# Two-layer trunk with retention and pooling mixer, convolution, gated FFNs, norms

A Trainium2 kernel in Tile, and a series of changes to it. Each change is traced through the code, then its result is given.

The kernel keeps a 1024 x 512 activation `X` in SBUF and updates it through a mixer, a gated FFN, a convolution module and a second gated FFN that ends in the final norm. Weights stream in the order of `plan`: `start_load` brings a chunk into a `wr` slot by DMA, and `split_load` cuts it into a high and a low float32r part in `wh` and `wl`, with two slots per tag. Most products are three float32r matmuls (`mm3`) into PSUM tiles of the pools `pmm` and `paux`, which ScalarE and VectorE then evacuate. The scheduler orders tiles and slots by their accesses. Inside `tc.manual_schedule` in `conv`, the listed engines (PE, DVE, Activation, SP) keep the order in which the code is written.

## The inputs

The reference program's inputs, by name, type and shape:

~~~text
x: float32 [1, 512, 1024]
positions: int32 [1, 512]
mixer_norm_g: float32 [2, 1024]
ffn_norm_g: float32 [2, 1024]
final_norm_g: float32 [1024]
ret_w_in: float32 [1, 1024, 2560]
ret_norm_g: float32 [1, 512]
pool_w: float32 [1, 4, 128, 128]
pool_scale: float32 [1, 512]
mix_w_out: float32 [1, 1024, 1024]
conv_w_pw1: float32 [1, 1024, 2048]
conv_b_pw1: float32 [1, 2048]
conv_w_dw: float32 [1, 31, 1024]
conv_b_dw: float32 [1, 1024]
conv_ln_g: float32 [1, 1024]
conv_ln_b: float32 [1, 1024]
conv_w_pw2: float32 [1, 1024, 1024]
conv_b_pw2: float32 [1, 1024]
ffn_w_gate: float32 [2, 1024, 2816]
ffn_w_up: float32 [2, 1024, 2816]
ffn_w_down: float32 [2, 2816, 1024]
~~~

## The kernel

This version passes the check below.

~~~python
from contextlib import ExitStack
import numpy as np
import concourse.bass as bass
import concourse.tile as tile
from concourse import mybir
from concourse._compat import with_exitstack
F32 = mybir.dt.float32
F32R = mybir.dt.float32r
I32 = mybir.dt.int32
AF = mybir.ActivationFunctionType
ALU = mybir.AluOpType
PSUM = bass.MemoryType.PSUM
P = 128
D = 1024
S = 512
KT = D // P
NT = S // P
H = 4
DFF = 2816
FT = DFF // P
FH = FT // 2
CW = 31
EPS = 1e-6
CHUNK = 2048
AHEAD = 1
WARM = 10
FULL = slice(0, S)
NDVE = 2
HALVES = (slice(0, S // 2), slice(S // 2, S))
_VEC = {}
_at = 0
for _n, _c in (("mix_g", 16), ("ffn_g", 16), ("fin_g", 8), ("ret_g", 4), ("pool_s", 4),
               ("b_pw1", 16), ("b_dw", 8), ("ln_g", 8), ("ln_b", 8), ("b_pw2", 8), ("dw", 256), ("dwc", CW * NDVE)):
    _VEC[_n] = (_at, _c)
    _at += _c
NVEC = _at
_CON = {}
_at = 0
for _n, _c in (("ident", 128), ("mask32", 32), ("invf", 1), ("ones", 1), ("invc", 64)):
    _CON[_n] = (_at, _c)
    _at += _c
NCON = _at
TWO_PI = 6.283185307179586476925286766559
S1 = 2048.0
MAGIC = 12582912.0
def _parts(bits, n):
    num = 0x6487ED5110B4611A62633145C06E0E68
    den = 1 << 124
    out = []
    from fractions import Fraction
    rest = Fraction(num, den)
    for _ in range(n):
        e = 0
        while rest >= Fraction(2) ** (e + 1):
            e += 1
        while rest < Fraction(2) ** e:
            e -= 1
        unit = Fraction(2) ** (e - bits + 1)
        part = (rest // unit) * unit
        out.append(float(part))
        rest -= part
        if rest == 0:
            break
    return out
@with_exitstack
def trunk(ctx: ExitStack, tc: tile.TileContext, a: dict):
    nc = tc.nc
    const = ctx.enter_context(tc.tile_pool(name="const", bufs=1))
    res = ctx.enter_context(tc.tile_pool(name="res", bufs=1))
    wp = ctx.enter_context(tc.tile_pool(name="wp", bufs=AHEAD + 1))
    xp = ctx.enter_context(tc.tile_pool(name="xp", bufs=1))
    wk = ctx.enter_context(tc.tile_pool(name="wk", bufs=2))
    sm = ctx.enter_context(tc.tile_pool(name="sm", bufs=2))
    pmm = ctx.enter_context(tc.tile_pool(name="pmm", bufs=3, space=PSUM))
    paux = ctx.enter_context(tc.tile_pool(name="paux", bufs=2, space=PSUM))
    vec = const.tile([P, NVEC], F32, name="vec")
    con = const.tile([P, NCON], F32, name="con")
    vg = const.tile([P, KT], F32, name="vg")
    def V(name, i=0, n=1):
        o, _ = _VEC[name]
        return vec[:, o + i:o + i + n]
    def C(name, i=0, n=None):
        o, w = _CON[name]
        return con[:, o + i:o + i + (w if n is None else n)]
    warm = sm.tile([P, 1], F32, tag="warm", name="warm", bufs=1)
    nc.vector.memset(warm, 0.0)
    nc.scalar.activation(warm, warm, AF.Identity)
    nc.sync.dma_start(vg, a["vec"][:, :KT])
    ident = C("ident")
    ones = C("ones")
    zero = wk.tile([P, S], mybir.dt.bfloat16, tag="act", name="zero")
    nc.vector.memset(zero, 0.0)
    idle = paux.tile([P, S], F32, tag="aux", name="ps_idle")
    for _ in range(WARM):
        nc.tensor.matmul(idle, lhsT=zero[:, :P], rhs=zero, start=True, stop=True)
    plan = []
    for name, n, kt, c in (("w_qk", 4, 8, 256), ("w_u", 2, 8, 256), ("w_v", 2, 4, 512),
                           ("w_g", 2, 4, 512), ("w_o", 4, 8, 256)):
        plan += [(name, i, kt, c) for i in range(n)]
    for layer in range(2):
        if layer:
            plan += [("w_pw1", i, 8, 256) for i in range(8)]
            plan += [("w_pw2", i, 8, 256) for i in range(4)]
        for half in range(2):
            plan += [(f"w_gu{layer}", half * FH + i, 8, 256) for i in range(FH)]
            plan += [(f"w_dn{layer}", half * 8 + i, FH, 128) for i in range(8)]
    ready = {}
    state = {"started": 0, "next": 0, "used": 0}
    raws = {}
    def start_load():
        i = state["started"]
        if i >= len(plan):
            return
        state["started"] += 1
        name, j, kt, c = plan[i]
        raw = wp.tile([P, CHUNK], F32, tag="wr", name=f"wr{i}", bufs=AHEAD + 1)
        if i == 0:
            for k in range(KT):
                s = slice(k * c, (k + 1) * c)
                nc.sync.dma_start(X[:, k, :], xT[k])
                nc.sync.dma_start(raw[:, s], a[name][j][:, s])
            nc.sync.dma_start(con, a["con"])
        else:
            pieces = 4 if i == 1 else 1
            step = kt * c // pieces
            for k in range(pieces):
                s = slice(k * step, (k + 1) * step)
                nc.sync.dma_start(raw[:, s], a[name][j][:, s])
        raws[i] = raw
    def split_load(pieces=1, apart=False):
        i = state["next"]
        if i >= len(plan):
            return
        if i not in raws:
            start_load()
        state["next"] += 1
        name, j, kt, c = plan[i]
        n = kt * c
        raw = raws.pop(i)
        wh = wp.tile([P, CHUNK], F32R, tag="wh", name=f"wh{i}")
        wl = wp.tile([P, CHUNK], F32R, tag="wl", name=f"wl{i}")
        ready[(name, j)] = (wh[:, :n].rearrange("p (k c) -> p k c", c=c),
                            wl[:, :n].rearrange("p (k c) -> p k c", c=c))
        pieces = KT if i == 0 else 4 if i == 1 else pieces
        step = n // pieces
        for k in range(pieces):
            s = slice(k * step, (k + 1) * step)
            nc.scalar.copy(wh[:, s], raw[:, s])
            if apart:
                yield
            nc.vector.tensor_tensor(wl[:, s], raw[:, s], wh[:, s].bitcast(F32), ALU.subtract)
            if i == 0:
                norm_input(k, vg[:, k:k + 1], None, xin)
            yield
    def chunk(name, j, ahead=AHEAD):
        i = state["used"]
        assert plan[i][:2] == (name, j), (plan[i], name, j)
        state["used"] += 1
        while state["next"] <= min(i + ahead, len(plan) - 1):
            for _ in split_load():
                pass
        return ready.pop((name, j))
    def mm3(out, wh, wl, xh, xl, start, stop):
        nc.tensor.matmul(out, lhsT=wh, rhs=xh, start=start, stop=False)
        nc.tensor.matmul(out, lhsT=wh, rhs=xl, start=False, stop=False)
        nc.tensor.matmul(out, lhsT=wl, rhs=xh, start=False, stop=stop)
    def feature_major(ps, wh, wl, xh, xl, cols=FULL, between={}, ks=range(KT)):
        for k in ks:
            if k in between:
                between[k]()
            for i in range(2):
                c = slice(i * P, (i + 1) * P)
                mm3(ps[:, i, cols], wh[:, k, c], wl[:, k, c], xh[k][:, cols], xl[k][:, cols], k == 0, k == KT - 1)
    def split_scaled(h, l, src, scale):
        nc.scalar.activation(h, src, AF.Identity, scale=scale)
        nc.vector.scalar_tensor_tensor(l, src, scale, h.bitcast(F32), ALU.mult, ALU.subtract)
    def split(h, l, src):
        nc.scalar.copy(h, src)
        nc.vector.tensor_tensor(l, src, h.bitcast(F32), ALU.subtract)
    X = res.tile([P, KT, S], F32, name="X")
    xT = a["xT"].rearrange("(k p) s -> k p s", p=P)
    xin = None
    xgh = [None] * KT
    xgl = [None] * KT
    def norm_input(k, gain, acc, pool=None):
        pool = pool or xp
        xgh[k] = pool.tile([P, S], F32R, tag=f"xgh{k}", name=f"xgh{k}")
        xgl[k] = pool.tile([P, S], F32R, tag=f"xgl{k}", name=f"xgl{k}")
        split_scaled(xgh[k], xgl[k], X[:, k, :], gain)
        if acc is not None:
            square(k, acc)
    def square(k, acc):
        if k == 0:
            nc.scalar.activation(acc, X[:, 0, :], AF.Square)
        else:
            sq = wk.tile([P, S], F32, tag="sq", name=f"sq{k}")
            nc.scalar.activation(sq, X[:, k, :], AF.Square)
            nc.vector.tensor_tensor(acc, acc, sq, ALU.add)
    def rsqrt(v, n, tag):
        y = sm.tile([P, n], F32, tag=f"rs_y{tag}", name="rs_y")
        t = sm.tile([P, n], F32, tag=f"rs_t{tag}", name="rs_t")
        hv = sm.tile([P, n], F32, tag=f"rs_h{tag}", name="rs_h")
        half = sm.tile([P, n], I32, tag=f"rs_i{tag}", name="rs_i")
        nc.vector.tensor_single_scalar(half, v.bitcast(I32), 1, ALU.logical_shift_right)
        nc.vector.tensor_scalar(y.bitcast(I32), half, -1.0, float(0x5F3759DF), ALU.mult, ALU.add)
        nc.vector.tensor_scalar_mul(hv, v, -0.5)
        for _ in range(3):
            nc.vector.tensor_tensor(t, y, y, ALU.mult)
            nc.vector.tensor_tensor(t, t, hv, ALU.mult)
            nc.vector.scalar_tensor_tensor(y, t, 1.5, y, ALU.add, ALU.mult)
        return y
    def token_sums(acc, cols=FULL):
        ps = paux.tile([P, S], F32, tag="aux", name="ps_ms")
        n = (cols.stop - cols.start) // P
        for t in range(n):
            at = cols.start + t * P
            nc.tensor.matmul(ps[:, t:t + 1], lhsT=acc[:, at:at + P], rhs=ones, start=True, stop=True)
        return ps[:, :n]
    def spread(v, name, out=None):
        n = v.shape[1]
        ps = paux.tile([P, S], F32, tag="aux", name=f"ps_{name}")
        for t in range(n):
            nc.tensor.matmul(ps[:, t * P:(t + 1) * P], lhsT=v[:, t:t + 1].to_broadcast([P, P]),
                             rhs=ident, start=True, stop=True)
        if out is None:
            out = wk.tile([P, n * P], F32, tag=f"bc_{name}", name=f"bc_{name}", bufs=1)
        nc.scalar.copy(out, ps[:, :n * P])
        return out
    def inv_rms(acc):
        v = sm.tile([P, NT], F32, tag="ms", name="ms")
        nc.vector.tensor_scalar(v, token_sums(acc), 1.0 / D, EPS, ALU.mult, ALU.add)
        return rsqrt(v, NT, "a4")
    def new_acc():
        return wk.tile([P, S], F32, tag="acc", name="acc", bufs=1)
    def pair(name):
        return pmm.tile([P, 2, S], F32, tag="mm", name=name)
    def add_residual(j, ps, gain=None, acc=None, bias=None):
        xx = X[:, 2 * j:2 * j + 2, :]
        if bias is None:
            nc.vector.tensor_tensor(xx, ps, xx, ALU.add)
        else:
            for i in range(2):
                nc.vector.scalar_tensor_tensor(X[:, 2 * j + i, :], ps[:, i, :], bias(2 * j + i),
                                               X[:, 2 * j + i, :], ALU.add, ALU.add)
        if acc is not None:
            for i in range(2):
                k = 2 * j + i
                if gain is not None:
                    norm_input(k, gain(k), acc)
                else:
                    square(k, acc)
    def both(ap):
        return ap.unsqueeze(1).to_broadcast([P, 2, S])
    def mixer():
        nonlocal xin
        with ExitStack() as m:
            mx = m.enter_context(tc.tile_pool(name="mx", bufs=1, reuse_waits="tile"))
            xin = mx
            acc = new_acc()
            wh0, wl0 = chunk("w_qk", 0)
            HP, HS = P // 2, S // 2
            posi = mx.tile([P, HS], I32, tag="u", name="posi")
            for i in range(2):
                nc.sync.dma_start(posi[i * HP:(i + 1) * HP], a["pos"][i * HS:(i + 1) * HS].partition_broadcast(HP))
            nc.sync.dma_start(vec, a["vec"])
            qk = [xp.tile([P, S], F32, tag=f"xgh{i}", name=f"qk{i}") for i in range(8)]
            pss = [pair("ps_qk0")]
            feature_major(pss[0], wh0, wl0, xgh, xgl)
            for k in range(KT):
                square(k, acc)
            rtok = inv_rms(acc)
            pss.append(pair("ps_qk1"))
            row = {}
            feature_major(pss[1], *chunk("w_qk", 1), xgh, xgl,
                          between={5: lambda: row.update(rb=spread(rtok, "rms"))})
            rb = row["rb"]
            ang = mx.tile([P, HS], F32, tag="win", name="ang", bufs=2)
            kq = mx.tile([P, HS], F32, tag="win", name="kq", bufs=2)
            cosr = mx.tile([P, S], F32, name="cosr")
            sinr = mx.tile([P, S], F32, name="sinr")
            nc.vector.tensor_copy(ang, posi)
            nc.vector.tensor_scalar_mul(ang, ang, C("invf"))
            for scale, bits, n in ((S1, 5, 10), (1.0, 12, 4)):
                nc.vector.tensor_scalar(kq, ang, 1.0 / (TWO_PI * scale), MAGIC, ALU.mult, ALU.add)
                nc.vector.tensor_scalar_sub(kq, kq, MAGIC)
                for c in _parts(bits, n):
                    nc.vector.scalar_tensor_tensor(ang, kq, -c * scale, ang, ALU.mult, ALU.add)
            nc.vector.tensor_scalar(ang, ang, 3.1415925, -3.1415925, ALU.min, ALU.max)
            nc.scalar.activation(kq, ang, AF.Abs)
            nc.vector.tensor_scalar(kq, kq, -1.0, TWO_PI / 4, ALU.mult, ALU.add)
            for src in range(2):
                ps_, ts_ = slice(src * HP, (src + 1) * HP), slice(src * HS, (src + 1) * HS)
                for dst in range(2):
                    pd = slice(dst * HP, (dst + 1) * HP)
                    nc.scalar.activation(cosr[pd, ts_], kq[ps_], AF.Sin)
                    nc.scalar.activation(sinr[pd, ts_], ang[ps_], AF.Sin, scale=2.0 * dst - 1.0)
            nc.vector.tensor_tensor(cosr, cosr, rb, ALU.mult)
            nc.vector.tensor_tensor(sinr, sinr, rb, ALU.mult)
            for j in range(4):
                if j > 1:
                    pss.append(pair(f"ps_qk{j}"))
                    feature_major(pss[j], *chunk("w_qk", j), xgh, xgl)
                for i in range(2):
                    q = qk[2 * j + i]
                    b = wk.tile([P, S], F32, tag="act", name="rot")
                    nc.scalar.copy(b[:HP], pss[j][HP:, i, :])
                    nc.scalar.copy(b[HP:], pss[j][:HP, i, :])
                    nc.vector.tensor_tensor(q, pss[j][:, i, :], cosr, ALU.mult)
                    nc.vector.tensor_tensor(b, b, sinr, ALU.mult)
                    nc.vector.tensor_tensor(q, q, b, ALU.add)
            dec = mx.tile([P, H, S], F32, name="dec")
            nc.sync.dma_start(dec, a["dec"].rearrange("h p s -> p h s"))
            pw = wk.tile([P, 4, P], F32, tag="gu", name="pw")
            pwh = mx.tile([P, 4, P], F32R, name="pwh")
            pwl = mx.tile([P, 4, P], F32R, name="pwl")
            nc.sync.dma_start(pw, a["pool_w"].rearrange("g c d -> c g d"))
            split(pwh, pwl, pw)
            mh = [None] * KT
            ml = [None] * KT
            for g in range(4):
                mh[4 + g] = mx.tile([P, S], F32R, name=f"mh{4 + g}")
                ml[4 + g] = mx.tile([P, S], F32R, name=f"ml{4 + g}")
            def pool_group(gi, ps):
                w = (2, 4, 8, 16)[gi]
                u = mx.tile([P, 16 + S], F32, tag="u", name="u")
                nc.vector.memset(u[:, :16], 0.0)
                nc.vector.tensor_tensor(u[:, 16:], ps, rb, ALU.mult)
                cur, d = u, 1
                while d < w:
                    nxt = mx.tile([P, 16 + S], F32, tag="win", name="win", bufs=2)
                    first = 16 - (w - 2 * d)
                    nc.vector.tensor_tensor(nxt[:, first:], cur[:, first:], cur[:, first - d:16 + S - d], ALU.add)
                    cur, d = nxt, 2 * d
                y = wk.tile([P, S], F32, tag="act", name="y")
                nc.vector.tensor_tensor(y[:, :16], cur[:, 16:32], C("invc", gi * 16, 16), ALU.mult)
                nc.vector.tensor_tensor(y[:, :16], y[:, :16], u[:, 16:32], ALU.subtract)
                nc.vector.scalar_tensor_tensor(y[:, 16:], cur[:, 32:], 1.0 / w, u[:, 32:], ALU.mult, ALU.subtract)
                yh = mx.tile([P, S], F32R, tag="yh", name="yh")
                yl = mx.tile([P, S], F32R, tag="yl", name="yl")
                split(yh, yl, y)
                po = paux.tile([P, S], F32, tag="aux", name=f"ps_p{gi}")
                mm3(po, pwh[:, gi, :], pwl[:, gi, :], yh, yl, True, True)
                split_scaled(mh[4 + gi], ml[4 + gi], po, V("pool_s", gi))
            for j in range(2):
                wh, wl = chunk("w_u", j)
                ps = pair(f"ps_u{j}")
                feature_major(ps, wh, wl, xgh, xgl)
                for i in range(2):
                    pool_group(2 * j + i, ps[:, i, :])
            def token_major(name, evac):
                pss = [pair(f"ps_{name}{i}") for i in range(2)]
                for j in range(2):
                    wh, wl = chunk(f"w_{name}", j)
                    for t2 in range(2):
                        for k in range(4):
                            kk = 4 * j + k
                            for t in range(2):
                                o = pss[t2][:, t, :]
                                ts = slice((2 * t2 + t) * P, (2 * t2 + t + 1) * P)
                                first, last = kk == 0, kk == KT - 1
                                nc.tensor.matmul(o, lhsT=xgh[kk][:, ts], rhs=wh[:, k, :], start=first, stop=False)
                                nc.tensor.matmul(o, lhsT=xgh[kk][:, ts], rhs=wl[:, k, :], start=False, stop=False)
                                nc.tensor.matmul(o, lhsT=xgl[kk][:, ts], rhs=wh[:, k, :], start=False, stop=last)
                        if j == 1:
                            for t in range(2):
                                evac(2 * t2 + t, pss[t2][:, t, :])
            v = [xp.tile([P, S], F32, tag=f"xgl{t}", name=f"v{t}") for t in range(NT)]
            token_major("v", lambda t, ps: nc.vector.tensor_scalar_mul(v[t], ps, rtok[:, t:t + 1]))
            pos_ = [pair(f"ps_o{i}") for i in range(2)]
            for h in range(H):
                sT = []
                for j in range(NT):
                    n = S - j * P
                    ps = paux.tile([P, S], F32, tag="aux", name=f"ps_s{h}{j}")
                    nc.tensor.matmul(ps[:, :n], lhsT=qk[4 + h][:, j * P:(j + 1) * P], rhs=qk[h][:, j * P:],
                                     start=True, stop=True)
                    s = mx.tile([P, n], F32, tag=f"sT{j}", name=f"sT{h}{j}", bufs=2)
                    nc.vector.tensor_tensor(s, ps[:, :n], dec[:, h, :n], ALU.mult)
                    sT.append(s)
                for i in range(NT):
                    for j in range(i + 1):
                        nc.tensor.matmul(pos_[i // 2][:, i % 2, h * P:(h + 1) * P],
                                         lhsT=sT[j][:, (i - j) * P:(i - j + 1) * P],
                                         rhs=v[j][:, h * P:(h + 1) * P], start=j == 0, stop=j == i)
            ret = [xp.tile([P, S], F32, tag=f"xgl{t}", name=f"ret{t}") for t in range(NT)]
            st = sm.tile([P, NT * H, 6], F32, name="st", bufs=1)
            ag = sm.tile([P, NT * H, 2], F32, name="ag", bufs=1)
            for i in range(NT):
                ps = pos_[i // 2][:, i % 2, :]
                for h in range(H):
                    nc.vector.bn_stats(st[:, i * H + h, :], ps[:, h * P:(h + 1) * P])
                for h in range(H):
                    nc.vector.bn_aggr(ag[:, i * H + h, :], st[:, i * H + h, :])
                o3 = ret[i].rearrange("p (h e) -> p h e", h=H)
                nc.vector.tensor_tensor(o3, ps.rearrange("p (h e) -> p h e", h=H),
                                        ag[:, i * H:(i + 1) * H, 0:1].to_broadcast([P, H, P]), ALU.subtract)
            var = sm.tile([P, NT * H], F32, name="var", bufs=1)
            nc.vector.tensor_scalar_add(var, ag[:, :, 1], EPS)
            rs = rsqrt(var, NT * H, "b")
            for i in range(NT):
                o3 = ret[i].rearrange("p (h e) -> p h e", h=H)
                nc.vector.tensor_tensor(o3, o3, rs[:, i * H:(i + 1) * H].unsqueeze(2).to_broadcast([P, H, P]),
                                        ALU.mult)
            def gate(t, ps):
                sg = xp.tile([P, S], F32, tag=f"xgl{4 + t}", name=f"sg{t}")
                nc.scalar.activation(sg, ps, AF.Silu, scale=rtok[:, t:t + 1])
                nc.vector.tensor_tensor(ret[t], ret[t], sg, ALU.mult)
            token_major("g", gate)
            acc = new_acc()
            for j2 in range(2):
                ws = [chunk("w_o", 2 * j2 + jj) for jj in range(2)]
                pss = [pair(f"ps_wo{2 * j2 + jj}") for jj in range(2)]
                for ks in ((4, 5, 6, 7), (0, 1, 2, 3)):
                    for jj in range(2):
                        wh, wl = ws[jj]
                        for k in ks:
                            if mh[k] is None:
                                pt = paux.tile([P, S], F32, tag="aux", name=f"ps_t{k}")
                                for t in range(NT):
                                    nc.tensor.transpose(pt[:, t * P:(t + 1) * P], ret[t][:, k * P:(k + 1) * P], ident)
                                mh[k] = mx.tile([P, S], F32R, tag=f"xgh{k}", name=f"mh{k}")
                                ml[k] = mx.tile([P, S], F32R, tag=f"xgl{k}", name=f"ml{k}")
                                split_scaled(mh[k], ml[k], pt, V("ret_g", k))
                            for i in range(2):
                                mm3(pss[jj][:, i, :], wh[:, k, i * P:(i + 1) * P], wl[:, k, i * P:(i + 1) * P],
                                    mh[k], ml[k], k == 4, k == 3)
                for jj in range(2):
                    add_residual(2 * j2 + jj, pss[jj], lambda k: V("ffn_g", k), acc)
            return acc
    def ffn(layer, acc, gain):
        with tc.tile_pool(name=f"hp{layer}", bufs=FH + 2, reuse_waits="tile") as hp:
            return ffn_in(layer, acc, gain, hp)
    def ffn_in(layer, acc, gain, hp):
        nacc = None
        row = {}
        for half in range(2):
            hh, hl = [], []
            def hidden(ps):
                t = wk.tile([P, 2, S], F32, tag="gu", name="gu")
                s = wk.tile([P, S], F32, tag="act", name="act")
                nc.vector.tensor_tensor(t, ps, both(row["rb"]), ALU.mult)
                nc.scalar.activation(s, t[:, 0, :], AF.Silu)
                nc.vector.tensor_tensor(s, s, t[:, 1, :], ALU.mult)
                hh.append(hp.tile([P, S], F32R, tag="hh", name=f"hh{len(hh)}"))
                hl.append(hp.tile([P, S], F32R, tag="hl", name=f"hl{len(hl)}"))
                split(hh[-1], hl[-1], s)
            pss = []
            for f in range(FH):
                wh, wl = chunk(f"w_gu{layer}", half * FH + f)
                pss.append(pair(f"ps_gu{f}"))
                late = {}
                if not half and f == 1:
                    r = inv_rms(acc)
                    late = {5: lambda: row.update(rb=spread(r, "rms"))}
                feature_major(pss[-1], wh, wl, xgh, xgl, between=late)
                while pss and row:
                    hidden(pss.pop(0))
            if half:
                nacc = new_acc()
            for j in range(3 if gain is None and half else 4):
                ps = pair(f"ps_dn{j}")
                for i in range(2):
                    down(ps, i, *chunk(f"w_dn{layer}", half * 8 + 2 * j + i), hh, hl)
                add_residual(j, ps, gain, nacc)
        if gain is None:
            finish(hh, hl, nacc)
        return nacc
    def down(ps, i, wh, wl, hh, hl, cols=FULL, between={}):
        for f in range(FH):
            if f in between:
                between[f]()
            mm3(ps[:, i, cols], wh[:, f, :], wl[:, f, :], hh[f][:, cols], hl[f][:, cols], f == 0, f == FH - 1)
    def finish(hh, hl, acc):
        A, B = HALVES
        for k in range(6):
            nc.scalar.activation(X[:, k, :], X[:, k, :], AF.Identity, scale=V("fin_g", k))
        ps = pair("ps_dn3")
        pts, stats = {}, {}
        def tail_add(i, cols):
            x = X[:, 6 + i, cols]
            nc.vector.tensor_tensor(x, ps[:, i, cols], x, ALU.add)
            sq = wk.tile([P, S // 2], F32, tag="sq", name="sqf")
            nc.scalar.activation(sq, x, AF.Square)
            nc.vector.tensor_scalar_mul(x, x, V("fin_g", 6 + i))
            return sq
        def turn(t, ks):
            if t not in pts:
                pts[t] = pair(f"ps_x{t}")
            for k in ks:
                nc.tensor.transpose(pts[t][:, k // 4, k % 4 * P:(k % 4 + 1) * P], X[:, k, t * P:(t + 1) * P], ident)
        def sums(cols, sqs):
            ps_ = stats[cols.start] = paux.tile([P, S], F32, tag="aux", name="ps_fs")
            for t in range(2):
                for n, src in enumerate([acc[:, cols]] + sqs):
                    nc.tensor.matmul(ps_[:, t:t + 1], lhsT=src[:, t * P:(t + 1) * P], rhs=ones,
                                     start=n == 0, stop=n == len(sqs))
        def scale_rows(cols):
            v = sm.tile([P, 2], F32, tag="ms2", name="ms")
            nc.vector.tensor_scalar(v, stats[cols.start][:, :2], 1.0 / D, EPS, ALU.mult, ALU.add)
            r = rsqrt(v, 2, "a2")
            for t in range(2):
                at = cols.start // P + t
                o = [wk.tile([P, S], F32, tag=g, name="o") for g in ("gu", "act")]
                nc.scalar.mul(o[0], pts[at][:, 0, :], r[:, t:t + 1])
                nc.vector.tensor_scalar_mul(o[1], pts[at][:, 1, :], r[:, t:t + 1])
                for i, q in enumerate((nc.scalar, nc.sync)):
                    q.dma_start(a["out"][at * P:(at + 1) * P, i * S:(i + 1) * S], o[i])
        w6 = chunk("w_dn1", 14)
        w7 = chunk("w_dn1", 15)
        down(ps, 0, *w6, hh, hl, A)
        s6 = tail_add(0, A)
        down(ps, 1, *w7, hh, hl, A)
        s7 = tail_add(1, A)
        def at3():
            sums(A, [s6, s7])
            turn(0, range(8))
        def at6():
            turn(1, range(8))
        down(ps, 0, *w6, hh, hl, B, {3: at3, 6: at6})
        scale_rows(A)
        s6 = tail_add(0, B)
        down(ps, 1, *w7, hh, hl, B)
        s7 = tail_add(1, B)
        sums(B, [s6, s7])
        for t in (2, 3):
            turn(t, range(8))
        scale_rows(B)
    def conv(acc):
        with ExitStack() as m:
            cx = m.enter_context(tc.tile_pool(name="cx", bufs=1, reuse_waits="tile"))
            cw = m.enter_context(tc.tile_pool(name="cw", bufs=2, reuse_waits="tile"))
            W = CW + S
            HS = S // 2
            d = cx.tile([P, KT, S], F32, name="d")
            zl = cx.tile([P, KT, S], F32R, name="zl")
            zh = cx.tile([P, KT, S], F32R, name="zh")
            dsum = new_acc()
            mus = cx.tile([P, S], F32, name="mus")
            lrs = cx.tile([P, S], F32, name="lrs")
            us, Rs, dgs = {}, {}, {}
            def gated(j, ps, cols, between=lambda: None):
                n = cols.stop - cols.start
                if j not in us:
                    us[j] = cw.tile([P, W], F32, tag="uv" if j < NDVE else "u", name=f"u{j}")
                    nc.vector.memset(us[j][:, :CW], 0.0)
                t = wk.tile([P, 2, n], F32, tag="gu", name="gu")
                s = wk.tile([P, n], F32, tag="act", name="act")
                nc.vector.tensor_tensor(t, ps[:, :, cols], rb[:, cols].unsqueeze(1).to_broadcast([P, 2, n]), ALU.mult)
                nc.scalar.activation(s, t[:, 1, :], AF.Sigmoid, bias=V("b_pw1", 8 + j))
                between()
                nc.vector.scalar_tensor_tensor(us[j][:, CW + cols.start:CW + cols.stop], t[:, 0, :], V("b_pw1", j), s,
                                               ALU.add, ALU.mult)
                if j < NDVE:
                    return
                if j not in Rs:
                    Rs[j] = cw.tile([P, 4, 28 + S], F32, tag="R", name=f"R{j}")
                    dgs[j] = cw.tile([P, 4, 8, 32], F32, tag="dg", name=f"dg{j}")
                    nc.gpsimd.tensor_tensor(
                        dgs[j].rearrange("p i g c -> p (i g) c"),
                        V("dw", 32 * j, 32).unsqueeze(2).to_broadcast([P, 32, 32]),
                        C("mask32").unsqueeze(1).to_broadcast([P, 32, 32]), ALU.mult)
                lo, hi = cols.start + 28 if cols.start else 0, cols.stop + 28
                for q in range(4):
                    nc.sync.dma_start(Rs[j][32 * q:32 * q + 32, :, lo:hi],
                                      us[j][:, q + lo:q + hi])
            def conv_tile(j, cols, between={}):
                if j < NDVE:
                    o = d[:, j, cols]
                    for q in range(CW):
                        at = slice(1 + q + cols.start, 1 + q + cols.stop)
                        if q == 0:
                            nc.vector.tensor_scalar(o, us[j][:, at], V("dwc", CW * j), V("b_dw", j), ALU.mult, ALU.add)
                        else:
                            nc.vector.scalar_tensor_tensor(o, us[j][:, at], V("dwc", CW * j + q), o, ALU.mult, ALU.add)
                else:
                    ps = paux.tile([P, S], F32, tag="aux", name=f"ps_c{j}")
                    n = cols.stop - cols.start
                    for g in range(8):
                        if g in between:
                            between[g]()
                        for i in range(4):
                            nc.tensor.matmul(ps[32 * i:32 * i + 32, :n], lhsT=dgs[j][:, i, g, :],
                                             rhs=Rs[j][:, i, 4 * g + cols.start:4 * g + cols.stop],
                                             start=g == 0, stop=g == 7, skip_group_check=True)
                    return ps[:, :n]
            PV = (NDVE, NDVE + 1)
            s1 = dsum
            s2 = cx.tile([P, S], F32, name="s2")
            piv = mus
            def bias_tile(j, ps):
                nc.scalar.activation(d[:, j, :], ps, AF.Identity, bias=V("b_dw", j))
            def second_sums(j, cols):
                sq = s2 if j == PV[0] else wk.tile([P, cols.stop - cols.start], F32, tag="sq", name="sqc")
                nc.scalar.activation(sq, d[:, j, cols], AF.Square)
                if j != PV[0]:
                    nc.vector.tensor_tensor(s2[:, cols], s2[:, cols], sq, ALU.add)
            def pivot_tile(j, ps, cols):
                dj = d[:, j, cols]
                nc.vector.scalar_tensor_tensor(dj, ps, V("b_dw", j), piv[:, cols], ALU.add, ALU.subtract)
                nc.vector.tensor_tensor(s1[:, cols], s1[:, cols], dj, ALU.add)
                second_sums(j, cols)
            def two(ap):
                return ap.unsqueeze(1).to_broadcast([P, 2, HS])
            def stats(cols):
                p1, p2 = token_sums(s1, cols), token_sums(s2, cols)
                mean = sm.tile([P, 2], F32, tag="lm", name="mean", bufs=1)
                var = sm.tile([P, 2], F32, tag="lv", name="var", bufs=1)
                t = sm.tile([P, 2], F32, tag="lt", name="msq", bufs=1)
                nc.vector.tensor_scalar_mul(mean, p1, 1.0 / D)
                nc.vector.tensor_scalar(var, p2, 1.0 / D, EPS, ALU.mult, ALU.add)
                nc.vector.tensor_tensor(t, mean, mean, ALU.mult)
                nc.vector.tensor_tensor(var, var, t, ALU.subtract)
                return mean, rsqrt(var, 2, "a2")
            def centre(j, cols):
                dj = d[:, j:j + 2, cols]
                nc.vector.tensor_tensor(dj, dj, two(mus[:, cols]), ALU.subtract)
            def swish(j, cols):
                dj = d[:, j:j + 2, cols]
                nc.vector.tensor_tensor(dj, dj, two(lrs[:, cols]), ALU.mult)
                for i in (j, j + 1):
                    nc.scalar.activation(d[:, i, cols], d[:, i, cols], AF.Silu, scale=V("ln_g", i), bias=V("ln_b", i))
            def split_z(j, cols):
                dj = d[:, j:j + 2, cols]
                nc.vector.tensor_copy(zh[:, j:j + 2, cols], dj)
                nc.vector.tensor_tensor(zl[:, j:j + 2, cols], dj, zh[:, j:j + 2, cols].bitcast(F32), ALU.subtract)
            row = {}
            def pivot():
                nc.vector.tensor_tensor(dsum, d[:, PV[0], :], d[:, PV[1], :], ALU.add)
                v = sm.tile([P, NT], F32, tag="lp", name="piv", bufs=1)
                nc.vector.tensor_scalar_mul(v, token_sums(dsum), 1.0 / (2 * P))
                row["piv"] = v
            def into_sums(j):
                dj = d[:, j, :]
                nc.vector.tensor_tensor(dj, dj, piv, ALU.subtract)
                if j not in PV:
                    nc.vector.tensor_tensor(s1, s1, dj, ALU.add)
                second_sums(j, FULL)
            pss = []
            for j in range(KT - 2):
                late = {}
                if j == 1:
                    r = inv_rms(acc)
                    late = {5: lambda: row.update(rb=spread(r, "rms"))}
                pss.append(pair(f"ps_pw{j}"))
                feature_major(pss[j], *chunk("w_pw1", j), xgh, xgl, between=late)
                if j:
                    rb = row["rb"]
                    for i in (0, 1) if j == 1 else (j,):
                        gated(i, pss[i], FULL)
                if j == PV[1] + 2:
                    pivot()
                if j > NDVE:
                    ps = conv_tile(j - 1, FULL)
                if j == PV[1] + 2:
                    spread(row["piv"], "mu", piv)
                    nc.vector.scalar_tensor_tensor(s1, piv, -2.0, dsum, ALU.mult, ALU.add)
                    for i in PV:
                        into_sums(i)
                if j > NDVE:
                    if j - 1 in PV:
                        bias_tile(j - 1, ps)
                    else:
                        pivot_tile(j - 1, ps, FULL)
            for j in range(NDVE):
                conv_tile(j, FULL)
                into_sums(j)
            A, B = HALVES
            zhs = [zh[:, k, :] for k in range(KT)]
            zls = [zl[:, k, :] for k in range(KT)]
            def note(name, f, *args):
                row[name] = f(*args)
            with tc.manual_schedule(engines={mybir.EngineType.PE, mybir.EngineType.DVE, mybir.EngineType.Activation,
                                             mybir.EngineType.SP}):
                p6, p7 = [pair(f"ps_pw{j}") for j in (6, 7)]
                w6 = chunk("w_pw1", 6)
                start_load()
                feature_major(p6, *w6, xgh, xgl, A)
                gated(6, p6, A)
                c5 = conv_tile(5, FULL)
                w7 = chunk("w_pw1", 7, 0)
                feature_major(p7, *w7, xgh, xgl, A)
                start_load()
                pivot_tile(5, c5, FULL)
                gated(7, p7, A)
                feature_major(p6, *w6, xgh, xgl, B)
                c6 = conv_tile(6, A)
                gated(6, p6, B)
                for _ in split_load():
                    pass
                pivot_tile(6, c6, A)
                pivot_tile(7, conv_tile(7, A), A)
                feature_major(p7, *w7, xgh, xgl, B, {4: lambda: note("A", stats, A),
                                                     7: lambda: spread(row["A"][0], "mu", mus[:, A])})
                centre(0, A)
                gated(7, p7, B, lambda: centre(2, A))
                c6 = conv_tile(6, B, {2: lambda: spread(row["A"][1], "lrs", lrs[:, A])})
                load = split_load(2, True)
                swish(0, A)
                centre(4, A)
                swish(2, A)
                split_z(0, A)
                centre(6, A)
                swish(4, A)
                split_z(2, A)
                pivot_tile(6, c6, B)
                swish(6, A)
                split_z(4, A)
                w0 = chunk("w_pw2", 0, 0)
                q0, q1 = [pair(f"ps_p2{j}") for j in range(2)]
                feature_major(q0, *w0, zhs, zls, A, ks=range(2))
                pivot_tile(7, conv_tile(7, B), B)
                split_z(6, A)
                for _ in range(3):
                    next(load)
                feature_major(q0, *w0, zhs, zls, A, {5: lambda: note("B", stats, B)}, ks=range(2, KT))
                w1 = chunk("w_pw2", 1, 0)
                feature_major(q1, *w1, zhs, zls, A, {0: lambda: spread(row["B"][0], "mu", mus[:, B]),
                                                     3: lambda: spread(row["B"][1], "lrs", lrs[:, B]),
                                                     4: lambda: (centre(0, B), next(load))})
                swish(0, B)
                centre(2, B)
                swish(2, B)
                split_z(0, B)
                centre(4, B)
                swish(4, B)
                split_z(2, B)
                centre(6, B)
                swish(6, B)
                split_z(4, B)
                split_z(6, B)
                for q, w, j in ((q0, w0, 0), (q1, w1, 0), (q0, w0, 2), (q1, w1, 2),
                                (q0, w0, 4), (q0, w0, 6), (q1, w1, 4), (q1, w1, 6)):
                    feature_major(q, *w, zhs, zls, B, ks=range(j, j + 2))
                for _ in split_load(4):
                    pass
            nacc = new_acc()
            for j in range(4):
                ps = (q0, q1)[j] if j < 2 else pair(f"ps_p2{j}")
                if j >= 2:
                    feature_major(ps, *chunk("w_pw2", j, 0 if j == 2 else AHEAD), zhs, zls)
                add_residual(j, ps, lambda k: V("ffn_g", 8 + k), nacc, bias=lambda k: V("b_pw2", k))
            return nacc
    acc = mixer()
    acc = ffn(0, acc, lambda k: V("mix_g", 8 + k))
    acc = conv(acc)
    acc = ffn(1, acc, None)
def _chunks(w, cols, kt=None):
    K, M = w.shape
    kt = K // P if kt is None else kt
    n = K // (kt * P)
    a = w.reshape(n, kt, P, M // cols, cols).transpose(0, 3, 2, 1, 4)
    return np.ascontiguousarray(a).reshape(n * (M // cols), P, kt * cols)
def _paired(a, b):
    K, M = a.shape
    return np.stack([a.reshape(K, M // P, P), b.reshape(K, M // P, P)], 2).reshape(K, 2 * M)
def _cols(v):
    return np.asarray(v).reshape(-1, P).T
def _constants():
    f = np.float32
    con = np.zeros((P, NCON), f)
    idx = np.arange(P)
    o = _CON["ident"][0]
    con[idx, o + idx] = 1.0
    con[idx, _CON["mask32"][0] + idx % 32] = 1.0
    half = P // 2
    inv = f(10000.0) ** (-np.arange(half, dtype=f) / f(half))
    con[:, _CON["invf"][0]] = np.tile(inv.astype(f), 2)
    con[:, _CON["ones"][0]] = 1.0
    for g, w in enumerate((2, 4, 8, 16)):
        o = _CON["invc"][0] + 16 * g
        con[:, o:o + 16] = (f(1.0) / np.minimum(np.arange(16) + 1, w).astype(f))[None]
    lg = np.log1p(-(2.0 ** (-5.0 - np.arange(H, dtype=f)))).astype(np.float64)
    rel = np.arange(S)[None, :] - idx[:, None]
    dec = np.where(rel >= 0, np.exp(lg[:, None, None] * np.maximum(rel, 0)), 0.0) * P ** -0.5
    return con, dec.astype(f)
def kernel(**inputs):
    import concourse.bacc as _bacc
    from concourse.bass_utils import run_bass_kernel_spmd as _run
    g = {k: np.asarray(v) for k, v in inputs.items()}
    w_in = g["ret_w_in"][0]
    con, dec = _constants()
    dw = np.zeros((32, D), np.float32)
    dw[1:] = g["conv_w_dw"][0]
    dw = dw.reshape(8, 4, KT, 4, 32).transpose(1, 4, 2, 3, 0).reshape(P, 256)
    order = np.arange(D).reshape(KT, P)
    order[NDVE:] = order[NDVE:].reshape(-1, 4, 32).transpose(0, 2, 1).reshape(-1, P)
    order = np.concatenate([order.reshape(-1), D + order.reshape(-1)])
    pw1 = g["conv_w_pw1"][0][:, order]
    vec = np.concatenate(
        [_cols(g["mixer_norm_g"]), _cols(g["ffn_norm_g"]), _cols(g["final_norm_g"]), _cols(g["ret_norm_g"]),
         _cols(g["pool_scale"]), _cols(g["conv_b_pw1"][0][order]), _cols(g["conv_b_dw"]), _cols(g["conv_ln_g"]),
         _cols(g["conv_ln_b"]), _cols(g["conv_b_pw2"]), dw,
         *(g["conv_w_dw"][0][:, j * P:(j + 1) * P].T for j in range(NDVE))], axis=1)
    ins = {
        "xT": g["x"][0].T, "pos": g["positions"][0], "vec": vec, "con": con, "dec": dec,
        "w_qk": _chunks(w_in[:, :1024], 256), "w_v": _chunks(w_in[:, 1024:1536], 512, 4),
        "w_g": _chunks(w_in[:, 1536:2048], 512, 4), "w_u": _chunks(w_in[:, 2048:], 256),
        "pool_w": g["pool_w"][0], "w_o": _chunks(g["mix_w_out"][0], 256),
        "w_pw1": _chunks(_paired(pw1[:, :D], pw1[:, D:]), 256), "w_pw2": _chunks(g["conv_w_pw2"][0], 256),
    }
    for i in range(2):
        ins[f"w_gu{i}"] = _chunks(_paired(g["ffn_w_gate"][i], g["ffn_w_up"][i]), 256)
        ins[f"w_dn{i}"] = _chunks(g["ffn_w_down"][i], P, FH)
    nc = _bacc.Bacc("TRN2", target_bir_lowering=False, num_devices=1)
    arrays, args = {}, {}
    for name, v in ins.items():
        v = np.ascontiguousarray(v)
        arrays[f"in_{name}"] = v
        args[name] = nc.dram_tensor(f"in_{name}", v.shape, mybir.dt.from_np(v.dtype), kind="ExternalInput").ap()
    args["out"] = nc.dram_tensor("out_0", (S, D), F32, kind="ExternalOutput").ap()
    with tile.TileContext(nc) as tc:
        trunk(tc, args)
    r = _run(nc, [arrays], core_ids=[0])
    return r.results[0]["out_0"].reshape(1, S, D)
~~~

## The check

Each version is built for the chip and then run in the instruction-level simulator with its race detector on. The run must end, and the outputs must be finite and agree with the reference within bounds. A version can fail by a data race (a PSUM bank conflict among them), a semaphore race, a deadlock, NaN or inf, wrong values, a read of memory that it has not written, or a refusal by the build. The simulator fills memory that was never written with NaN and refuses most reads of bytes that still belong to an earlier tile. Tile gives a tile its slot at its first write; tiles of one tag take their slots in the order in which the code first writes them, while other ready work may be reordered; a deadlock over slots is found when the kernel is built.

## Change 1, to the kernel above

~~~diff
--- before.py
+++ after.py
@@ -88,6 +88,8 @@
     nc.sync.dma_start(vg, a["vec"][:, :KT])
     ident = C("ident")
     ones = C("ones")
+    onesr = sm.tile([P, 2], F32R, name="onesr", bufs=1)
+    nc.vector.memset(onesr.bitcast(F32), 1.0)
     zero = wk.tile([P, S], mybir.dt.bfloat16, tag="act", name="zero")
     nc.vector.memset(zero, 0.0)
     idle = paux.tile([P, S], F32, tag="aux", name="ps_idle")
@@ -216,6 +218,15 @@
             at = cols.start + t * P
             nc.tensor.matmul(ps[:, t:t + 1], lhsT=acc[:, at:at + P], rhs=ones, start=True, stop=True)
         return ps[:, :n]
+    def split_sums(acc):
+        h = wk.tile([P, S], F32R, tag="sq", name="acch")
+        l = wk.tile([P, S], F32R, tag="act", name="accl")
+        split(h, l, acc)
+        ps = paux.tile([P, S], F32, tag="aux", name="ps_ms")
+        for t in range(NT):
+            for n, src in enumerate((h, l)):
+                nc.tensor.matmul(ps[:, 2 * t:2 * t + 2], lhsT=src[:, t * P:(t + 1) * P], rhs=onesr, start=n == 0, stop=n == 1)
+        return ps[:, :2 * NT].rearrange("p (t two) -> p t two", two=2)[:, :, 0]
     def spread(v, name, out=None):
         n = v.shape[1]
         ps = paux.tile([P, S], F32, tag="aux", name=f"ps_{name}")
@@ -226,9 +237,9 @@
             out = wk.tile([P, n * P], F32, tag=f"bc_{name}", name=f"bc_{name}", bufs=1)
         nc.scalar.copy(out, ps[:, :n * P])
         return out
-    def inv_rms(acc):
+    def inv_rms(acc, sums=split_sums):
         v = sm.tile([P, NT], F32, tag="ms", name="ms")
-        nc.vector.tensor_scalar(v, token_sums(acc), 1.0 / D, EPS, ALU.mult, ALU.add)
+        nc.vector.tensor_scalar(v, sums(acc), 1.0 / D, EPS, ALU.mult, ALU.add)
         return rsqrt(v, NT, "a4")
     def new_acc():
         return wk.tile([P, S], F32, tag="acc", name="acc", bufs=1)
~~~

The change adds a two-column float32r tile `onesr` and a `split_sums` that splits `acc` into high and low float32r parts, and makes it the default in `inv_rms`. Two things are to be checked: whether `onesr`, filled by a memset through `bitcast(F32)`, is a legal float32r matmul operand, and whether `acch` and `accl` can take `sq` and `act` slots wherever `inv_rms` runs.

`nc.vector.memset(onesr.bitcast(F32), 1.0)` writes the `F32R` tile through a float32 view, so its output type is that of the memset of `warm`. The mantissa of 1.0 is all zeros, so it is exact at any mantissa width. The view is the same tile, which orders the write before the matmuls, and `h` and `l` are `F32R` like `onesr`. Each `t` opens and closes its own group over two columns. By the Trainium skill ("PSUM — Partial Sum Buffer"), a later start clears bits of the bank and not data, so finished columns stay. `[:, :, 0]` leaves four columns, which is `NT`.

`inv_rms` runs in `mixer`, in `ffn_in` at `f == 1` and in `conv` at `j == 1`, none inside the manual schedule. Tags `sq` and `act` have two slots each. Every earlier `sq` tile ends at its add into the sum, and every earlier `act` tile has its last reader written before the call. `acch` and `accl` end at eight matmuls that read only them and `onesr` and write one `aux` tile, as `token_sums` did, so their slots come free without waiting on later work.

Verdict: it passes the check.

Result: the version passed the check.

## Change 2, to the kernel above

~~~diff
--- before.py
+++ after.py
@@ -146,8 +146,6 @@
         for k in range(pieces):
             s = slice(k * step, (k + 1) * step)
             nc.scalar.copy(wh[:, s], raw[:, s])
-            if apart:
-                yield
             nc.vector.tensor_tensor(wl[:, s], raw[:, s], wh[:, s].bitcast(F32), ALU.subtract)
             if i == 0:
                 norm_input(k, vg[:, k:k + 1], None, xin)
@@ -641,6 +639,8 @@
                 if j == 1:
                     r = inv_rms(acc)
                     late = {5: lambda: row.update(rb=spread(r, "rms"))}
+                if j == PV[1] + 2:
+                    late = {6: pivot}
                 pss.append(pair(f"ps_pw{j}"))
                 feature_major(pss[j], *chunk("w_pw1", j), xgh, xgl, between=late)
                 if j:
@@ -648,15 +648,12 @@
                     for i in (0, 1) if j == 1 else (j,):
                         gated(i, pss[i], FULL)
                 if j == PV[1] + 2:
-                    pivot()
-                if j > NDVE:
-                    ps = conv_tile(j - 1, FULL)
-                if j == PV[1] + 2:
                     spread(row["piv"], "mu", piv)
                     nc.vector.scalar_tensor_tensor(s1, piv, -2.0, dsum, ALU.mult, ALU.add)
                     for i in PV:
                         into_sums(i)
                 if j > NDVE:
+                    ps = conv_tile(j - 1, FULL)
                     if j - 1 in PV:
                         bias_tile(j - 1, ps)
                     else:
@@ -694,7 +691,7 @@
                 centre(0, A)
                 gated(7, p7, B, lambda: centre(2, A))
                 c6 = conv_tile(6, B, {2: lambda: spread(row["A"][1], "lrs", lrs[:, A])})
-                load = split_load(2, True)
+                load = split_load(2)
                 swish(0, A)
                 centre(4, A)
                 swish(2, A)
@@ -710,34 +707,28 @@
                 feature_major(q0, *w0, zhs, zls, A, ks=range(2))
                 pivot_tile(7, conv_tile(7, B), B)
                 split_z(6, A)
-                for _ in range(3):
-                    next(load)
+                next(load)
                 feature_major(q0, *w0, zhs, zls, A, {5: lambda: note("B", stats, B)}, ks=range(2, KT))
+                next(load)
                 w1 = chunk("w_pw2", 1, 0)
                 feature_major(q1, *w1, zhs, zls, A, {0: lambda: spread(row["B"][0], "mu", mus[:, B]),
-                                                     3: lambda: spread(row["B"][1], "lrs", lrs[:, B]),
-                                                     4: lambda: (centre(0, B), next(load))})
-                swish(0, B)
+                                                     5: lambda: spread(row["B"][1], "lrs", lrs[:, B])})
+                centre(0, B)
                 centre(2, B)
-                swish(2, B)
-                split_z(0, B)
-                centre(4, B)
-                swish(4, B)
-                split_z(2, B)
-                centre(6, B)
-                swish(6, B)
-                split_z(4, B)
+                for j in range(0, KT, 2):
+                    swish(j, B)
+                    if j < 4:
+                        centre(j + 4, B)
+                    if j:
+                        split_z(j - 2, B)
                 split_z(6, B)
-                for q, w, j in ((q0, w0, 0), (q1, w1, 0), (q0, w0, 2), (q1, w1, 2),
-                                (q0, w0, 4), (q0, w0, 6), (q1, w1, 4), (q1, w1, 6)):
-                    feature_major(q, *w, zhs, zls, B, ks=range(j, j + 2))
-                for _ in split_load(4):
-                    pass
+                feature_major(q0, *w0, zhs, zls, B)
+                feature_major(q1, *w1, zhs, zls, B)
             nacc = new_acc()
             for j in range(4):
                 ps = (q0, q1)[j] if j < 2 else pair(f"ps_p2{j}")
                 if j >= 2:
-                    feature_major(ps, *chunk("w_pw2", j, 0 if j == 2 else AHEAD), zhs, zls)
+                    feature_major(ps, *chunk("w_pw2", j), zhs, zls)
                 add_residual(j, ps, lambda k: V("ffn_g", 8 + k), nacc, bias=lambda k: V("b_pw2", k))
             return nacc
     acc = mixer()
~~~

The change runs `pivot` inside the `w_pw1` matmuls, moves `conv_tile` after the pivot sums, and simplifies weight splitting and second-half ordering in the manual schedule. Two things are to be checked: whether two `next(load)` calls write all of `w_pw2` chunk 1's `wh` and `wl` before `q1` reads them, and whether `d[:, PV[0], :]` and `d[:, PV[1], :]` are written before `pivot` reads them.

`load = split_load(2)` only makes a generator; its body starts at the first `next(load)`. By then `start_load` has fetched entries 60 and 61 of `plan` (`w_pw2` chunks 0 and 1), and `for _ in split_load():` has moved `state["next"]` to 61. Each piece now copies 1024 columns into `wh`, subtracts into `wl` and yields, so two calls write all 2048 columns. Both stand before `w1 = chunk("w_pw2", 1, 0)`, which finds `state["next"]` at 62 and only pops. Their slots were `w7`'s, last read by the `B` pass of `p7`, written earlier.

`PV` is (2, 3). `bias_tile` writes row 2 of `d` at `j == 3` and row 3 at `j == 4`; `pivot` runs at step 6 of `j == 5`. `into_sums` and `conv_tile(4)` follow the spread into `piv`.

In the second half every pair 0, 2, 4, 6 still passes `centre`, `swish`, `split_z` in that order before the `B` passes. Those passes finish with `w0` and `w1`, whose slots `chunk("w_pw2", 2)` then takes for entries 62 and 63.

Verdict: it passes the check.

Result: the version passed the check.

## Change 3, on top of change 2

This one passes the check and is taken as given; some later changes start from it.

~~~diff
--- before.py
+++ after.py
@@ -127,7 +127,7 @@
                 s = slice(k * step, (k + 1) * step)
                 nc.sync.dma_start(raw[:, s], a[name][j][:, s])
         raws[i] = raw
-    def split_load(pieces=1, apart=False):
+    def split_load(pieces=1):
         i = state["next"]
         if i >= len(plan):
             return
~~~

## Change 4, on top of change 1

~~~diff
--- before.py
+++ after.py
@@ -279,7 +279,7 @@
             feature_major(pss[0], wh0, wl0, xgh, xgl)
             for k in range(KT):
                 square(k, acc)
-            rtok = inv_rms(acc)
+            rtok = inv_rms(acc, token_sums)
             pss.append(pair("ps_qk1"))
             row = {}
             feature_major(pss[1], *chunk("w_qk", 1), xgh, xgl,
~~~

The change passes `token_sums` to the mixer's `inv_rms` call and leaves the other calls on the default `split_sums`. Two things are to be checked: whether `token_sums(acc)` returns the `[P, NT]` operand that `inv_rms` expects, and whether the calls in `ffn_in` and `conv` may use `onesr`, written through `bitcast(F32)`, as a float32r matmul operand.

`token_sums` has the default `cols=FULL`, so `n` is 512 // 128 = 4. Four matmuls, each with `start=True, stop=True`, put one column each into `ps[:, t:t + 1]`, and `ps[:, :n]` is a 128 x 4 operand, the shape of `v` in `inv_rms`. Their operands `acc` and `ones` are both float32. `ones` lies in `con`, whose DMA `start_load` issues for entry 0 when the mixer calls `chunk("w_qk", 0)`, ahead of `inv_rms(acc, token_sums)`.

In `ffn_in` and `conv` the default `split_sums` stays. `onesr` is an `F32R` tile filled once through a float32 view of the same bytes, so the memset writes an ordinary float32 output and is ordered before each matmul that reads the tile. The value 1.0 has a zero mantissa and is exact as float32r. The other operand is `h` or `l`, also `F32R`. `[:, :, 0]` takes one of each two equal columns, four in all, so these calls hand `inv_rms` the same 128 x 4 shape.

Verdict: it passes the check.

Result: the version passed the check.

## Change 5, on top of change 3

~~~diff
--- before.py
+++ after.py
@@ -647,13 +647,14 @@
                     rb = row["rb"]
                     for i in (0, 1) if j == 1 else (j,):
                         gated(i, pss[i], FULL)
+                if j > NDVE:
+                    ps = conv_tile(j - 1, FULL)
                 if j == PV[1] + 2:
+                    pivot()
                     spread(row["piv"], "mu", piv)
                     nc.vector.scalar_tensor_tensor(s1, piv, -2.0, dsum, ALU.mult, ALU.add)
                     for i in PV:
                         into_sums(i)
-                if j > NDVE:
-                    ps = conv_tile(j - 1, FULL)
                     if j - 1 in PV:
                         bias_tile(j - 1, ps)
                     else:
@@ -703,6 +704,7 @@
                 swish(6, A)
                 split_z(4, A)
                 w0 = chunk("w_pw2", 0, 0)
+                w1 = chunk("w_pw2", 1, 0)
                 q0, q1 = [pair(f"ps_p2{j}") for j in range(2)]
                 feature_major(q0, *w0, zhs, zls, A, ks=range(2))
                 pivot_tile(7, conv_tile(7, B), B)
@@ -710,7 +712,6 @@
                 next(load)
                 feature_major(q0, *w0, zhs, zls, A, {5: lambda: note("B", stats, B)}, ks=range(2, KT))
                 next(load)
-                w1 = chunk("w_pw2", 1, 0)
                 feature_major(q1, *w1, zhs, zls, A, {0: lambda: spread(row["B"][0], "mu", mus[:, B]),
                                                      5: lambda: spread(row["B"][1], "lrs", lrs[:, B])})
                 centre(0, B)
~~~

The change moves `conv_tile` ahead of the pivot block, adds a `pivot()` call there, and takes `w1` before the `q0` matmuls. Two things are to be checked: whether `bias_tile` still runs for both `PV` tiles before `pivot` reads them, and whether the later `next(load)` calls split a chunk whose `wh` and `wl` slots can be free at that point in the manual schedule.

`PV` is (2, 3). With `if j > NDVE:` moved up, `if j - 1 in PV:` falls inside `if j == PV[1] + 2:`, entered only at `j == 5`, where `j - 1` is 4. `bias_tile` never runs, and `pivot` reads rows 2 and 3 of `d` unwritten. A run would show that as a read of memory that it has not written, but the build comes first.

At `w1 = chunk("w_pw2", 1, 0)`, `state["next"]` is 61, so the call itself splits entry 61. The first `next(load)` then begins entry 62, `w_pw2` chunk 2, a third `wh` tile. The tag's two slots are held by `w0` and `w1`, so Activation stops at `nc.scalar.copy(wh[:, s], raw[:, s])`.

`w0` and `w1` are last read by the `B` passes of `q0` and `q1`. Those need `split_z` of `B`, which needs `swish` of `B` on Activation, written behind the stopped copy in an order the manual schedule fixes. The circle is closed. The raw tile of entry 62 stays held, entry 63 takes the second `wr` slot, and the load of entry 64 waits too.

Verdict: it deadlocks.

Result: the version deadlocked.

~~~text
DeadlockException: Deadlock detected!
Tile wh62_4802 (needed by I-4804, InstTensorCopy from kernel.py::148) is waiting for a slot of tag 'wh' of pool 'wp' (bufs=2); all of that tag's slots are held by wh60_4541, wh61_4742.
Tile wr64_5153 (needed by I-5154, InstDMACopy from kernel.py::128) is waiting for a slot of tag 'wr' of pool 'wp' (bufs=2); all of that tag's slots are held by wr62_4800, wr63_5082.
If the tiles on a line above must be live at the same time, raise bufs= for their tag or give some of them another tag.
  line 803, in kernel: with tile.TileContext(nc) as tc:
~~~

## Change 6, on top of change 3

~~~diff
--- before.py
+++ after.py
@@ -728,7 +728,7 @@
             for j in range(4):
                 ps = (q0, q1)[j] if j < 2 else pair(f"ps_p2{j}")
                 if j >= 2:
-                    feature_major(ps, *chunk("w_pw2", j), zhs, zls)
+                    feature_major(ps, *chunk("w_pw2", j, 0 if j == 2 else AHEAD), zhs, zls)
                 add_residual(j, ps, lambda k: V("ffn_g", 8 + k), nacc, bias=lambda k: V("b_pw2", k))
             return nacc
     acc = mixer()
~~~

The change sets the look-ahead of `chunk("w_pw2", 2)` to zero and keeps the default for the chunk after it. Two things are to be checked: whether `chunk` itself loads and splits `w_pw2` chunk 2 when no earlier `split_load` has done so, and whether the two splits made at `j == 3` find `wh` and `wl` slots released by earlier matmuls.

In the version it starts from, the manual block splits entries 59, 60 and 61 of `plan` and leaves `state["started"]` and `state["next"]` at 62. At `j == 2`, `chunk("w_pw2", 2, 0)` has `i` = 62, so the condition is 62 <= 62 and the loop runs once. `split_load` does not find 62 in `raws` and calls `start_load`, which takes 62 too. The whole chunk is split, and `ready.pop` returns it. Its `wh` and `wl` slots were those of `w0`, last read by `feature_major(q0, *w0, zhs, zls, B)`.

At `j == 3`, `i` is 63 and `ahead` is 1, so entries 63 and 64 are split. Entry 63 takes the slots of `w1`, last read by `feature_major(q1, *w1, zhs, zls, B)`. Entry 64 takes those of entry 62, whose readers are the matmuls of `j == 2`, written before this call. The `wr` slots follow the same pairs, 61 to 63 and 62 to 64, and each raw tile's copy and subtraction come earlier. No release depends on a later instruction.

Verdict: it passes the check.

Result: the version passed the check.
